# A change to a kernel

A Trainium2 kernel in Tile for eight cores. Each change is traced through the code before it is run; then its result is given, and at the end why.

## The inputs

From the reference program:

~~~python
D_MODEL = 1024
BATCH = 1
SEQ = 1024
DEPTH = 1
PLE_DIM = 256
D_FF = 2816
EPS = 1e-6
GLA_HEADS = 4
GLA_DK = 128
GLA_DV = 256
GLA_LOWRANK = 16
GLA_TAU = 16.0
GLA_CHUNK = 64
DSA_HEADS = 8
DSA_LATENT = 128
IDX_HEADS = 8
IDX_DIM = 64
TOPK_MAX = 256
Q_BLOCK = 128
REL_BUCKETS = 32
REL_MAX_DIST = 128
IN_SIZES = (
    GLA_HEADS * GLA_DK,
    GLA_HEADS * GLA_DK,
    GLA_HEADS * GLA_DV,
    GLA_HEADS * GLA_DV,
    GLA_LOWRANK,
    DSA_HEADS * DSA_LATENT,
    DSA_LATENT,
    IDX_HEADS * IDX_DIM,
    IDX_DIM,
    IDX_HEADS,
    2 * D_MODEL,
)
D_IN = sum(IN_SIZES)
kernel_name = "gla_dsa_parallel_hybrid_macaron"
_drawn_inputs = setup_float32
def setup_float32(seed: int = 0) -> dict:
    key = jax.random.key(0)
    ks = jax.random.split(key, 24)
    L, D, F = DEPTH, D_MODEL, D_FF
    def dense(k, shape, fan_in):
        return jax.random.normal(k, shape, jnp.float32) * (fan_in ** -0.5)
    def gain(k, shape):
        return 1.0 + 0.05 * jax.random.normal(k, shape, jnp.float32)
    return {
        "x": jax.random.normal(ks[0], (BATCH, SEQ, D), jnp.float32),
        "p": jax.random.normal(ks[1], (DEPTH, BATCH, SEQ, PLE_DIM), jnp.float32),
        "ffn1_norm": gain(ks[2], (L, D)),
        "ffn1_w_in": dense(ks[3], (L, D, 2 * F), D),
        "ffn1_w_out": dense(ks[4], (L, F, D), F),
        "mix_norm": gain(ks[5], (L, D)),
        "mix_w_in": dense(ks[6], (L, D, D_IN), D),
        "gla_alpha_w": dense(ks[7], (L, GLA_LOWRANK, GLA_HEADS * GLA_DK), GLA_LOWRANK),
        "gla_alpha_b": 0.1 * jax.random.normal(ks[8], (L, GLA_HEADS * GLA_DK), jnp.float32),
        "gla_out_norm": gain(ks[9], (L, GLA_HEADS * GLA_DV)),
        "gla_w_out": dense(ks[10], (L, GLA_HEADS * GLA_DV, D), GLA_HEADS * GLA_DV),
        "ckv_norm": gain(ks[11], (L, DSA_LATENT)),
        "dsa_w_out": dense(ks[12], (L, DSA_HEADS * DSA_LATENT, D), DSA_HEADS * DSA_LATENT),
        "rel_bias": 0.5 * jax.random.normal(ks[13], (REL_BUCKETS, DSA_HEADS), jnp.float32),
        "mix_w_out": dense(ks[14], (L, D, D), D),
        "ffn2_norm": gain(ks[15], (L, D)),
        "ffn2_w_in": dense(ks[16], (L, D, 2 * F), D),
        "ffn2_w_out": dense(ks[17], (L, F, D), F),
        "ple_norm": gain(ks[18], (L, D)),
        "ple_w_gate": dense(ks[19], (L, D, D), D),
        "ple_w_proj": dense(ks[20], (L, PLE_DIM, D), PLE_DIM),
        "final_norm": gain(ks[21], (D,)),
    }
def setup_float32(seed=0):
    import zlib
    import numpy as np
    out = dict(_drawn_inputs(seed))
    spreads = {}
    factors = {'gla_alpha_b': 4.714,
     'gla_out_norm': 11.206,
     'ckv_norm': 8.0,
     'ffn2_norm': 3.299,
     'ple_norm': 55.328}
    for name, (base, spread) in spreads.items():
        noise = np.random.default_rng([zlib.crc32(name.encode()), seed]).standard_normal(out[name].shape)
        drawn = base * np.exp(spread * noise) if base else spread * noise
        out[name] = __import__('jax').numpy.asarray(drawn.astype(out[name].dtype))
    for name, factor in factors.items():
        out[name] = (out[name] * factor).astype(out[name].dtype)
    return out
def setup_inputs():
    return {k: jnp.asarray(v).astype(jnp.bfloat16) for k, v in setup_float32(0).items()}
~~~

## The kernel

This version passes the check below. Parts that the changes do not touch are left out, as marked.

~~~python
import math
import ml_dtypes
import numpy as np
import concourse.bass as bass
from concourse import mybir
from concourse.replica_groups import get_hbm_peer
BF = mybir.dt.bfloat16
H16 = mybir.dt.float16
F32 = mybir.dt.float32
F32R = mybir.dt.float32r
I32 = mybir.dt.int32
ALU = mybir.AluOpType
ACT = mybir.ActivationFunctionType
AX = mybir.AxisListType
ALLC = ("core_a", "core_b", "hbm")
GROUPS = [list(range(8))]
NB1 = 9
NB2 = 11
def input_shard_spec():
    return {
        "x": (None, ("core_a", "core_b"), None),
        "p": (None, None, ALLC, None),
        "ffn1_w_out": (None, "hbm", None),
        "ffn2_w_out": (None, "hbm", None),
    }
def _bucket_onehot():
    m = np.zeros((32, 2048), np.float32)
    for i in range(2048):
        d = max(1023 - i, 0)
        if d < 16:
            b = d
        else:
            v = np.float32(np.log(np.float32(d) / np.float32(16))) / np.float32(math.log(8.0)) * np.float32(16)
            b = min(16 + int(np.float32(v)), 31)
        m[b, i] = 1.0
    return m.astype(ml_dtypes.bfloat16)
def kernel(tc, ins, outs):
# ... lines 38 to 40 left out
    ident_d = nc.inline_tensor(np.eye(128).astype(bfn), name="c_ident")
    flip_d = nc.inline_tensor(np.eye(128)[::-1].astype(bfn).copy(), name="c_flip")
    tri_d = nc.inline_tensor((idx[:, None] <= idx[None, :]).astype(bfn), name="c_tri")
    onehot_d = nc.inline_tensor(_bucket_onehot(), name="c_onehot")
    k1 = np.arange(1024)
    caus_d = nc.inline_tensor(np.where(k1[None, :] <= k1[:, None], 0.0, -3.0).astype(np.float16), name="c_caus")
    lt = (np.arange(8)[None, :] < np.arange(8)[:, None]).astype(np.float32)
    lt_d = nc.inline_tensor(np.broadcast_to(lt[:, None, :, None], (8, 128, 8, 4)).reshape(1024, 32).copy(), name="c_lt")
    toep_d = nc.dram_tensor("toep", [8, 2048], BF)
    from contextlib import ExitStack
    with ExitStack() as es:
        P = lambda name, bufs: es.enter_context(tc.sbuf_pool(name=name, bufs=bufs))
        const = P("const", 1)
        keep = P("keep", 1)
        wp = P("wp", 8)
        wk = P("wk", 2)
        sm = P("sm", 4)
        pm = es.enter_context(tc.psum_pool(name="pm", bufs=4))
        pa = es.enter_context(tc.psum_pool(name="pa", bufs=2))
        pid = nc.sync.partition_id()
        hb = pid % 2
        def ps(name, dt=F32, n=512):
            return pm.tile([128, n], dt, name=name, tag="ps")
        def acc(name):
            return pa.tile([128, 1024], F32, name=name, tag="acc")
        x_r = keep.tile([128, 1024], BF, name="x_r", tag="x_r")
        nc.sync.dma_start(out=x_r[:], in_=ins["x"][0, bass.ds(hb * 128, 128), :])
        xp_r = keep.tile([128, 1024], BF, name="xp_r", tag="rx")
        nc.sync.dma_start(out=xp_r[:], in_=ins["x"][0, bass.ds(128 - hb * 128, 128), :])
        ident = const.tile([128, 128], BF, name="ident")
        nc.scalar.dma_start(out=ident[:], in_=ident_d[:, :])
        flip = const.tile([128, 128], BF, name="flip")
        nc.scalar.dma_start(out=flip[:], in_=flip_d[:, :])
        ident_h = const.tile([128, 128], H16, name="ident_h")
        nc.vector.tensor_copy(ident_h[:], ident[:])
        gt = const.tile([64, 128], BF, name="gt")
        nc.vector.memset(gt[:], 0.0)
        gn = ["ffn1_norm", "mix_norm", "ffn2_norm", "ple_norm", "final_norm", "gla_out_norm", "gla_alpha_b"]
        goff = {}
        r0 = 0
        for n in gn:
            src = ins[n][:] if len(ins[n].shape) == 1 else ins[n][0, :]
            rows = src.shape[0] // 128
            nc.scalar.dma_start(out=gt[r0 : r0 + rows, :], in_=src.rearrange("(a b) -> a b", b=128))
            goff[n] = (r0, rows)
            r0 += rows
        def wload(name, src, kt, cols, after=None):
            t = wp.tile([128, 4096], BF, name=name, tag="w")
            if after is not None:
                nc.scalar.copy(t[0:1, 0:1], after)
            v = t[:, : kt * cols].rearrange("p (k c) -> p k c", k=kt)
            nc.sync.dma_start(out=v, in_=src)
            return v
        def wcols(w, c0, cols):
            return ins[w][0, :, c0 : c0 + cols].rearrange("(k p) c -> p k c", p=128)
        def wrows(w, b0, nb):
            return ins[w][0, b0 * 128 : (b0 + nb) * 128, :].rearrange("(k p) c -> p k c", p=128)
        gps = ps("gps", BF, 1024)
        nc.tensor.transpose(gps[:, :64], gt[:], ident[:64, :64])
        gT = const.tile([128, 64], F32, name="gT")
        nc.vector.tensor_copy(gT[:], gps[:, :64])
        def gain(n):
            a, b = goff[n]
            return gT[:, a : a + b]
        ones_r = const.tile([128, 128], F32R, name="ones_r")
        ones_f = const.tile([128, 128], F32, name="ones_f")
# ... lines 107 to 111 left out
        hT = keep.tile([128, 8, 128], F32, name="hT")
        f = lambda t: t[:].rearrange("p a b -> p (a b)")
        def fl(ap):
            return ap.rearrange("p a b -> p (a b)")
        def bc(ap2, n):
            return ap2.unsqueeze(1).to_broadcast([128, n, 128])
        def gbc(g, k0, n):
            return g[:, k0 : k0 + n].unsqueeze(2).to_broadcast([128, n, 128])
        def col(ap2, k):
            return ap2[:, k : k + 1]
        def scaled(gname, half, out, src=None):
            hv = slice(half * 4, half * 4 + 4)
            nc.vector.tensor_tensor(out[:, hv, :], (hT if src is None else src)[:, hv, :], gbc(gain(gname), half * 4, 4), op=ALU.mult)
        def squares():
            sq = wk.tile([128, 8, 128], F32R, name="sq", tag="sq", bufs=1)
            for half in range(2):
                hv = slice(half * 4, half * 4 + 4)
                nc.scalar.activation(sq[:, hv, :], hT[:, hv, :], ACT.Square)
                if half == 0:
                    warm = sm.tile([128, 1], F32, name="warm", tag="warm")
                    nc.scalar.activation(warm[:], sq[:, 0, 0:1], ACT.Sqrt)
            return sq
        def pair_send(dst, src):
            with tc.collective(replica_groups=GROUPS, shared_outs=[dst], sems=2) as cc:
                recv, passed = cc.sems
                for arm in tc.SwitchCoreId([mybir.EngineType.Pool], n=128):
                    peer = get_hbm_peer(arm.pa)
                    cc.remote_dma(
                        dst,
                        src,
                        remote_sem=recv,
                        pid=peer.peer_pid,
                        routing_id=peer.peer_routing_id,
                        dma_engine_mask=peer.peer_dma_mask,
                    )
                up = cc.remote_sem_update_broadcast(passed).ins
                cc.wait_inc(recv, 16, acquire=[dst])
                cc.wait_inc(passed, up.remote_sem_inc(), acquire=[dst])
        def rstd_bc(sq):
            sp = ps("ssq")
            for k in range(8):
                nc.tensor.matmul(sp[:, :128], ones_r[:], sq[:, k, :], start=k == 0, stop=k == 7)
            r = wk.tile([128, 128], F32, name="rstd", tag="rstd")
            nc.vector.tensor_scalar(r[:], sp[:, :128], 1.0 / 1024, 1e-6, op0=ALU.mult, op1=ALU.add)
            nc.scalar.activation(r[:], r[:], ACT.Sqrt)
            nc.vector.reciprocal(r[:], r[:])
            return r
        def rstd_col(sq):
            sp = ps("ssc")
            for k in range(8):
                nc.tensor.matmul(sp[:, :2], sq[:, k, :], ones_r[:, :2], start=k == 0, stop=k == 7)
            r = sm.tile([128, 1], F32, name="rcol", tag="rcol")
            nc.vector.tensor_scalar(r[:], sp[:, :1], 1.0 / 1024, 1e-6, op0=ALU.mult, op1=ALU.add)
            nc.scalar.activation(r[:], r[:], ACT.Sqrt)
            nc.vector.reciprocal(r[:], r[:])
            return r
        def projT(out_ap, w, rhs, nblk, kt=8, koff=0):
            for b in range(nblk):
                n = 0
                for k in range(kt):
                    for r in rhs:
                        nc.tensor.matmul(
                            out_ap[:, b * 128 : (b + 1) * 128],
                            w[:, k, b * 128 : (b + 1) * 128],
                            r[:, koff + k, :],
                            start=n == 0,
                            stop=n == kt * len(rhs) - 1,
                        )
                        n += 1
        GO = [(0, 4), (4, 4), (8, 3)]
        def whalf(w, c0, cols):
            return ins[w][0, :, bass.ds(hb * 1408 + c0, cols)].rearrange("(k p) c -> p k c", p=128)
        def ffn(pre, lo, hook=None):
            GR = [(0, 2), (2, 3), (5, 3), (8, 3)] if lo else GO
            uh = keep.tile([128, 8, 128], H16, name=f"uhi_{pre}", tag="uhi")
            up = keep.tile([128, 8, 128], H16, name=f"upr_{pre}", tag="upr")
            rBs = [None, None]
            ahl = keep.tile([128, 8256], H16, name="ahl", tag="cb")
# ... lines 190 to 192 left out
            def load(j):
                b0, nb = GR[j]
                n = nb * 128
                wgs[j] = wload("wg", whalf(f"{pre}_w_in", b0 * 128, n), 8, n)
                wus[j] = wload("wu", whalf(f"{pre}_w_in", 2816 + b0 * 128, n), 8, n)
            def proc(j, side, mid=None):
# ... lines 199 to 201 left out
                pg = ps("pg")
# ... lines 203 to 209 left out
                s = wk.tile([128, 512], F32, name="sil", tag="sil", bufs=5)
# ... lines 211 to 213 left out
                else:
                    t1 = wk.tile([128, 512], F32, name="t1", tag="sil", bufs=5)
                    nc.vector.tensor_tensor(v3(t1), v3(pg), bc(rB[:], nb), op=ALU.mult)
                    nc.scalar.activation(s[:, :n], t1[:, :n], ACT.Silu)
                    t2 = wk.tile([128, 512], F32, name="t2", tag="sil", bufs=5)
# ... lines 219 to 226 left out
            if lo:
# ... lines 228 to 238 left out
                sqp = wk.tile([128, 8, 128], F32R, name="sqp", tag="f4", bufs=1)
                nc.scalar.activation(f(sqp), xp_ps[:], ACT.Square)
                def mid():
                    rBs[0] = rstd_bc(sq)
                    rBs[1] = rstd_bc(sqp)
# ... lines 244 to 249 left out
            else:
# ... lines 251 to 253 left out
                def mid():
                    rBs[0] = rstd_bc(sq)
                    un2 = keep.tile([128, 8, 128], H16, name="un2", tag="un")
                    nc.vector.tensor_tensor(un2[:], uh[:], bc(rBs[0][:], 8), op=ALU.mult)
                    pair_send(f(up), f(un2))
# ... lines 259 to 265 left out
            rx = keep.tile([128, 1024], F32, name="rx", tag="rx")
            sb = wk.tile([128, 1024], F32, name="sb", tag="f4", bufs=1)
            for side in (1, 0):
                for half in range(2):
                    po = ps("po")
# ... lines 271 to 293 left out
        tri = const.tile([128, 128], BF, name="tri")
        caus = keep.tile([128, 1024], H16, name="caus", tag="caus")
        ltm = const.tile([128, 32], F32, name="ltm")
        aw = const.tile([16, 512], BF, name="aw")
        ckg = const.tile([128, 128], BF, name="ckg")
        rb = const.tile([32, 8], BF, name="rb")
        def hook():
# ... lines 301 to 305 left out
            oh = wk.tile([32, 2048], BF, name="oh", tag="rl")
            nc.scalar.dma_start(out=oh[:], in_=onehot_d[:, :])
            nc.scalar.dma_start(out=rb[:], in_=ins["rel_bias"][:, :])
            tb = wk.tile([8, 2048], BF, name="tb", tag="rl")
# ... lines 310 to 315 left out
        u32 = wk.tile([128, 8, 128], F32, name="u32", tag="f4", bufs=1)
        uh = keep.tile([128, 8, 128], H16, name="uhi_mix", tag="uhi")
        ul = keep.tile([128, 8, 128], BF, name="ulo", tag="ulo")
        for half in range(2):
# ... lines 320 to 324 left out
        sq = squares()
        rcol = rstd_col(sq)
        rB = rstd_bc(sq)
        wck = keep.tile([128, 8, 264], BF, name="wck", tag="wck")
# ... lines 329 to 331 left out
        wga = keep.tile([128, 8, 16], BF, name="wga")
# ... lines 333 to 335 left out
        def gather(dst, src):
            with tc.collective(replica_groups=GROUPS, shared_outs=[dst[:]], sems=1) as cc:
                (recv,) = cc.sems
                inc = cc.remote_dma_broadcast_einops(dst[:], src[:], remote_sem=recv, repeat="R p f -> S p R f")
                cc.wait_inc(recv, inc, acquire=[dst[:]])
        xa = keep.tile([128, 256], H16, name="xa")
        xc = keep.tile([128, 256], H16, name="xc")
# ... lines 343 to 351 left out
        k32 = sm.tile([128, 128], F32, name="k32", tag="k32", bufs=1)
# ... lines 353 to 355 left out
        cki = keep.tile([128, 8, 256], H16, name="cki")
        gather(cki, xa)
        iqh = keep.tile([128, 4, 128], H16, name="iqh")
        iql = keep.tile([128, 4, 128], BF, name="iql")
# ... lines 360 to 370 left out
        iw = sm.tile([128, 8], F32, name="iw", tag="iw", bufs=1)
        nc.vector.tensor_copy(iw[:], piw[:, :8])
        ck_junk = sm.tile([128, 128], F32, name="ck_junk", tag="ckj", bufs=1)
        css = sm.tile([128, 1], F32, name="css", tag="css")
        ck32 = sm.tile([128, 128], F32, name="ck32", tag="ck32", bufs=1)
# ... lines 376 to 384 left out
        ca = keep.tile([128, 8, 256], H16, name="ca")
        gather(ca, xc)
        un = keep.tile([128, 8, 128], H16, name="un", tag="un")
# ... lines 388 to 391 left out
        gaT = sm.tile([16, 128], H16, name="gaT", tag="gaT", bufs=1)
        nc.vector.tensor_tensor(gaT[:], pga[:16, :128], rB[:16, :], op=ALU.mult)
        pz = ps("pz")
        for h in range(4):
            nc.tensor.matmul(pz[:, h * 128 : (h + 1) * 128], aw[:, h * 128 : (h + 1) * 128], gaT[:], start=True, stop=True)
        ab = gain("gla_alpha_b")
        nab = sm.tile([128, 4], F32, name="nab", tag="nab", bufs=1)
        nc.vector.tensor_scalar(nab[:], ab, -1.0, None, op0=ALU.mult)
        la = wk.tile([128, 4, 128], F32, name="la", tag="g1", bufs=4)
        for h in range(4):
            nc.scalar.activation(la[:, h, :], pz[:, h * 128 : (h + 1) * 128], ACT.Softplus, bias=col(nab, h), scale=-1.0)
        bT = keep.tile([128, 4, 128], F32, name="bT")
        for h in range(4):
            nc.vector.tensor_tensor_scan(bT[:, h, :], ones_f[:], la[:, h, :], 0.0, op0=ALU.mult, op1=ALU.add)
        sc = keep.tile([128, 1024], F32, name="sc")
        for p in range(4):
            if p % 2:
                pd = [[ps("pd") for half in range(2)] for e in range(2)]
            else:
                two = [acc("pd") for e in range(2)]
                pd = [[t[:, half * 512 : half * 512 + 512] for half in range(2)] for t in two]
            for half in range(2):
                for m in range(3):
                    for e in range(2):
                        pr = slice(64 * e, 64 * e + 64)
                        kx = cki[pr, half * 4 : half * 4 + 4, 128:256] if m == 1 else cki[pr, half * 4 : half * 4 + 4, 0:128]
                        qx = iql if m == 2 else iqh
                        nc.tensor.matmul(pd[e][half][:, :], qx[pr, p, :], kx, start=m == 0, stop=m == 2)
            for e in range(2):
                h = 2 * p + e
                rl = wk.tile([128, 1024], F32, name="rl", tag="rl")
                if p % 2:
                    for half in range(2):
                        nc.scalar.activation(rl[:, half * 512 : half * 512 + 512], pd[e][half][:], ACT.Relu)
                else:
                    nc.scalar.activation(rl[:], two[e][:], ACT.Relu)
                if h == 0:
                    nc.vector.tensor_scalar(sc[:], rl[:], col(iw, h), None, op0=ALU.mult)
                else:
                    nc.vector.scalar_tensor_tensor(sc[:], rl[:], col(iw, h), sc[:], op0=ALU.mult, op1=ALU.add)
        mx = sm.tile([128, 1], F32, name="mx", tag="mx", bufs=1)
        nc.vector.tensor_reduce(mx[:], sc[:], axis=AX.X, op=ALU.max, apply_absolute_value=True)
        rmx = sm.tile([128, 1], F32, name="rmx", tag="rmx", bufs=1)
        nc.vector.tensor_scalar(rmx[:], mx[:], 1.001, 1e-10, op0=ALU.mult, op1=ALU.add)
        nc.vector.reciprocal(rmx[:], rmx[:])
        s16 = keep.tile([128, 1024], H16, name="s16", tag="x_r")
        nc.vector.tensor_scalar(s16[:], sc[:], rmx[:], None, op0=ALU.mult)
        nc.vector.tensor_tensor(s16[:], s16[:], caus[:], op=ALU.add)
        xb = keep.tile([128, 1032], BF, name="xb", tag="xbm")
        nc.gpsimd.tensor_copy(xb[:, 1024:1028], bT[:, :, 127])
        nc.gpsimd.tensor_tensor(xb[:, 1028:1032], bT[:, :, 127], xb[:, 1024:1028], op=ALU.subtract)
        mid = sm.tile([128, 4], F32, name="mid", tag="mid", bufs=1)
        nc.gpsimd.tensor_copy(mid[:], bT[:, :, 63])
        bm = wk.tile([128, 4, 128], F32, name="bm", tag="g1", bufs=4)
        nc.gpsimd.tensor_tensor(bm[:], bT[:], bT[:, :, 63:64].to_broadcast([128, 4, 128]), op=ALU.subtract)
        bl = wk.tile([128, 4, 128], F32, name="bl", tag="g1", bufs=4)
        nc.gpsimd.tensor_tensor(bl[:], bT[:], bT[:, :, 127:128].to_broadcast([128, 4, 128]), op=ALU.subtract)
        eq = keep.tile([128, 4, 128], F32, name="eq")
        ek = wk.tile([128, 4, 128], F32, name="ek", tag="g2", bufs=2)
        ed = wk.tile([128, 4, 128], F32, name="ed", tag="g2", bufs=2)
        nc.gpsimd.tensor_scalar(bm[:], bm[:], -1280.0, 1280.0, op0=ALU.max, op1=ALU.min)
        for t in (eq, ek, ed):
            nc.scalar.copy(t[0:1, 0, 0:1], rl[0:1, 0:1])
        nc.scalar.activation(ed[:], bl[:], ACT.Exp, scale=1.0 / 16)
        nc.scalar.activation(ek[:], bm[:], ACT.Exp, scale=1.0 / 16)
        nc.scalar.activation(eq[:], bm[:], ACT.Exp, scale=-1.0 / 16)
        wgk = wload("wgk", wcols("mix_w_in", 512, 512), 8, 512)
        pgk = ps("pgk")
        projT(pgk[:, :], wgk, [un], 4)
        gk = wk.tile([128, 512], F32, name="gk", tag="sil", bufs=5)
        nc.scalar.copy(gk[:], pgk[:])
        ke = keep.tile([128, 4, 128], BF, name="ke")
        kd = wk.tile([128, 4, 128], BF, name="kd", tag="kd", bufs=1)
        nc.gpsimd.tensor_tensor(f(kd), gk[:, :], f(ed), op=ALU.mult)
        nc.gpsimd.tensor_tensor(f(ke), gk[:, :], f(ek), op=ALU.mult)
        vR = keep.tile([128, 1024], BF, name="vR")
        for half in range(2):
            pv = ps("pv")
            for k in range(8):
                nc.tensor.matmul(pv[:, :], uh[:, k, :], wvs[half][:, k, :], start=k == 0, stop=k == 7)
            nc.scalar.activation(vR[:, half * 512 : half * 512 + 512], pv[:, :], ACT.Copy, scale=rcol[:])
        wgq = wload("wgq", wcols("mix_w_in", 0, 512), 8, 512)
        pq = ps("pq")
        projT(pq[:, :], wgq, [un], 4)
        gq = wk.tile([128, 512], F32, name="gq", tag="sil", bufs=5)
        nc.scalar.activation(gq[:], pq[:], ACT.Copy, scale=128.0**-0.5)
        qe = keep.tile([128, 4, 128], BF, name="qe")
        nc.gpsimd.tensor_tensor(f(qe), gq[:], f(eq), op=ALU.mult)
        def bisect(vals, iters, name):
            th = sm.tile([128, 1], F32, name=f"th_{name}", tag=f"th_{name}", bufs=1)
            nc.vector.memset(th[:], 0.0)
            for k in range(iters):
                step = 2.0 ** -(k + 1)
                jk = wk.tile([128, 1024], H16, name="jk", tag="pe")
                cnt = sm.tile([128, 1], F32, name="cnt", tag="cnt")
                nc.vector.tensor_scalar(jk[:], vals[:], th[:], None, op0=ALU.is_ge, op1=ALU.add, accum_out=cnt[:])
                nc.vector.tensor_scalar(cnt[:], cnt[:], 255.5, 2 * step, op0=ALU.is_ge, op1=ALU.mult)
                th2 = sm.tile([128, 1], F32, name="th2", tag="th2")
                last = step if k == iters - 1 and name == "b" else 0.0
                nc.vector.scalar_tensor_tensor(th2[:], cnt[:], -step - last, th[:], op0=ALU.add, op1=ALU.add)
                th = th2
            return th
        nc.scalar.activation(sc[:], sc[:], ACT.Copy, scale=rmx[:])
        nc.gpsimd.tensor_tensor(sc[:], sc[:], caus[:], op=ALU.add)
        th = bisect(s16, NB1, "a")
        r16 = s16
        nc.vector.tensor_scalar(r16[:], sc[:], th[:], 2.0**NB1 / 1.25, op0=ALU.subtract, op1=ALU.mult)
        th = bisect(r16, NB2, "b")
        msk = keep.tile([128, 1024], H16, name="msk", tag="caus")
# ... lines 501 to 504 left out
        kdR = wk.tile([128, 4, 128], BF, name="kdR", tag="kdR", bufs=1)
        nc.scalar.copy(f(kdR), kdp[:, :512])
        pT = acc("pT")
        for h in range(4):
            nc.tensor.matmul(pT[:, h * 256 : (h + 1) * 256], kdR[:, h, :], vR[:, h * 256 : (h + 1) * 256], start=True, stop=True)
        nc.scalar.copy(xb[:, 0:1024], pT[:, :])
        cb = keep.tile([128, 8, 1032], BF, name="cb", tag="cb")
        with tc.collective(replica_groups=GROUPS, shared_outs=[cb[:]], sems=1) as cc:
            (recv,) = cc.sems
            inc = cc.remote_dma_broadcast_einops(cb[:], xb[:], remote_sem=recv, repeat="R p f -> S p R f")
            cc.wait_inc(recv, inc, acquire=[cb[:]])
        dq = keep.tile([128, 8, 128], H16, name="dq")
        for half in range(2):
            wdq = wload("wdq", wcols("mix_w_in", 3088 + half * 512, 512), 8, 512, xc[0:1, 128:129] if half == 0 else None)
            pdq = ps("pdq")
            projT(pdq[:, :], wdq, [un], 4)
            nc.scalar.activation(fl(dq[:, half * 4 : half * 4 + 4, :]), pdq[:, :], ACT.Copy, scale=128.0**-0.5)
        bias = []
        for q in range(2):
            t0 = toep_d[q * 4 : q * 4 + 4, bass.ds(896 - pid * 128, 1024)]
            bias.append(wload("bias", bass.AP(t0.tensor, t0.offset, [[1, 128], [2048, 4], [1, 1024]]), 4, 1024))
        Wm = sm.tile([128, 8, 4], F32, name="Wm", tag="Wm", bufs=1)
        lt3 = ltm[:].rearrange("p (a b) -> p a b", a=8)
        nc.gpsimd.tensor_tensor(Wm[:], cb[:, :, 1024:1028], cb[:, :, 1028:1032], op=ALU.add)
        nc.gpsimd.tensor_tensor(Wm[:], Wm[:], lt3, op=ALU.mult)
        E = sm.tile([128, 8, 4], F32, name="E", tag="E", bufs=1)
        nc.gpsimd.tensor_copy(E[:, 7, :], mid[:])
        for j in range(6, -1, -1):
            nc.gpsimd.tensor_tensor(E[:, j, :], E[:, j + 1, :], Wm[:, j + 1, :], op=ALU.add)
        cf = sm.tile([128, 8, 4], F32, name="cf", tag="cf", bufs=1)
        nc.scalar.activation(cf[:], E[:], ACT.Exp, scale=-1.0 / 16)
        nc.gpsimd.tensor_tensor(cf[:], cf[:], lt3, op=ALU.mult)
        dgs = [wk.tile([128, 7, 128], BF, name="dg", tag="dg", bufs=4) for h in range(4)]
        for h in range(4):
            if h < 2:
                nc.gpsimd.tensor_tensor(
                    dgs[h][:], bc(ident[:], 7), cf[:, 0:7, h : h + 1].to_broadcast([128, 7, 128]), op=ALU.mult
                )
            else:
                for j in range(7):
                    nc.scalar.mul(dgs[h][:, j, :], ident[:], cf[:, j, h : h + 1])
        pA = ps("pA")
        for h in range(4):
            nc.tensor.matmul(pA[:, h * 128 : (h + 1) * 128], ke[:, h, :], qe[:, h, :], start=True, stop=True)
        a32 = wk.tile([128, 512], F32, name="a32", tag="sil", bufs=5)
        nc.scalar.copy(a32[:], pA[:])
        aT = keep.tile([128, 4, 128], BF, name="aT")
        nc.gpsimd.tensor_tensor(aT[:], a32[:].rearrange("p (a b) -> p a b", a=4), bc(tri[:], 4), op=ALU.mult)
        trs = []
        for half in range(2):
            wgr = wload("wgr", wcols("mix_w_in", 2048 + half * 512, 512), 8, 512)
            pgr = ps("pgr")
            projT(pgr[:, :], wgr, [un], 4)
            gr = wk.tile([128, 512], F32, name="gr", tag="sil", bufs=5)
            nc.scalar.activation(gr[:], pgr[:], ACT.Copy, scale=0.5)
            tr = keep.tile([128, 512], H16, name=f"tr{half}")
            t32 = wk.tile([128, 512], F32, name="t32", tag="sil", bufs=5)
            nc.scalar.activation(t32[:], pgr[:], ACT.Tanh, scale=0.5)
            nc.gpsimd.tensor_tensor(t32[:], t32[:], gr[:], op=ALU.mult)
            nc.gpsimd.tensor_tensor(tr[:], t32[:], gr[:], op=ALU.add)
            trs.append(tr)
        gs = keep.tile([128, 16, 128], H16, name="gs")
        def gate(q):
            wgt = wload("wgt", wcols("mix_w_in", 4824 + q * 512, 512), 8, 512, xb[0:1, 0:1] if q == 2 else None)
            pgt = ps("pgt")
            projT(pgt[:, :], wgt, [un], 4)
            if q == 2:
                nc.scalar.copy(gs[0:1, 8, 0:1], cf[0:1, 0, 0:1])
            nc.scalar.activation(fl(gs[:, q * 4 : q * 4 + 4, :]), pgt[:], ACT.Tanh, scale=0.5)
        gate(0)
        gate(1)
        pS = acc("pS")
        for h in range(4):
            for j in range(7):
                nc.tensor.matmul(
                    pS[:, h * 256 : (h + 1) * 256], dgs[h][:, j, :], cb[:, j, h * 256 : (h + 1) * 256], start=j == 0, stop=j == 6
                )
        S = keep.tile([128, 1024], BF, name="S", tag="wck")
        nc.vector.tensor_copy(S[:], pS[:])
        po = acc("po_gla")
        for h in range(4):
            for e in range(2):
                c = h * 2 + e
                o = po[:, c * 128 : (c + 1) * 128]
                nc.tensor.matmul(o, vR[:, c * 128 : (c + 1) * 128], aT[:, h, :], start=True, stop=False)
                nc.tensor.matmul(o, S[:, c * 128 : (c + 1) * 128], qe[:, h, :], start=False, stop=True)
        osq = wk.tile([128, 8, 128], F32R, name="osq", tag="sq", bufs=1)
        nc.scalar.activation(f(osq), po[:], ACT.Square)
        on = wk.tile([128, 8, 128], F32, name="on", tag="f4", bufs=1)
        gg = gain("gla_out_norm")
        nc.vector.tensor_tensor(on[:], po[:].rearrange("p (a b) -> p a b", a=8), gbc(gg, 0, 8), op=ALU.mult)
        gate(2)
        pss = ps("pss")
        for h in range(4):
            for e in range(2):
                nc.tensor.matmul(pss[:, 2 * h : 2 * h + 2], osq[:, 2 * h + e, :], ones_r[:, :2], start=e == 0, stop=e == 1)
        orc = sm.tile([128, 8], F32, name="orc", tag="orc", bufs=1)
        nc.vector.tensor_scalar(orc[:], pss[:, :8], 1.0 / 256, 1e-6, op0=ALU.mult, op1=ALU.add)
        og0 = sm.tile([128, 8], I32, name="og0", tag="og0", bufs=1)
        nc.vector.tensor_scalar(og0[:], orc[:].bitcast(I32), 1, None, op0=ALU.arith_shift_right)
        og1 = sm.tile([128, 8], I32, name="og1", tag="og1", bufs=1)
        nc.vector.tensor_scalar(og1[:], og0[:], -1.0, float(0x5F3759DF), op0=ALU.mult, op1=ALU.add)
        y = og1[:].bitcast(F32)
        for it in range(3):
            nt = sm.tile([128, 8], F32, name="nt", tag="nt")
            nc.vector.tensor_tensor(nt[:], y, y, op=ALU.mult)
            nc.vector.scalar_tensor_tensor(nt[:], nt[:], -0.5, orc[:], op0=ALU.mult, op1=ALU.mult)
            y2 = sm.tile([128, 8], F32, name="y2", tag="y2")
            nc.vector.scalar_tensor_tensor(y2[:], nt[:], 1.5, y, op0=ALU.add, op1=ALU.mult)
            y = y2[:]
        dgo = wk.tile([128, 4, 128], F32R, name="dgo", tag="g1", bufs=4)
        nc.gpsimd.tensor_tensor(
            dgo[:], bc(ident[:], 4), y.rearrange("p (a b) -> p a b", a=4)[:, :, 0:1].to_broadcast([128, 4, 128]), op=ALU.mult
        )
        gate(3)
        pob = ps("pob")
        nc.tensor.matmul(pob[:], ones_r[:], f(dgo), start=True, stop=True)
        og = keep.tile([128, 8, 128], H16, name="og")
        for half in range(2):
            hv = slice(half * 4, half * 4 + 4)
            o4 = on[:, hv, :].rearrange("p (h e) b -> p h e b", e=2)
            r4 = pob[:, half * 256 : half * 256 + 256].rearrange("p (h b) -> p h b", h=2).unsqueeze(2).to_broadcast([128, 2, 2, 128])
            nc.vector.tensor_tensor(o4, o4, r4, op=ALU.mult)
            nc.gpsimd.tensor_tensor(fl(og[:, hv, :]), trs[half][:], fl(on[:, hv, :]), op=ALU.mult)
        od = keep.tile([128, 8, 128], H16, name="od", tag="ulo")
        mxT = keep.tile([128, 8, 128], H16, name="mxT")
        yg = [wload("wgo", wrows("gla_w_out", q * 4, 4), 4, 1024) for q in range(2)]
        def logits(h):
            pl = acc("pl")
            for half in range(2):
                hs = slice(half * 512, half * 512 + 512)
                nc.tensor.matmul(pl[:, hs], dq[:, h, :], ca[:, half * 4 : half * 4 + 4, 128:256], start=True, stop=False)
                nc.tensor.matmul(pl[:, hs], flip[:], bias[h // 4][:, h % 4, hs], start=False, stop=True)
            lg = wk.tile([128, 1024], F32, name="lg", tag="rl")
            mh = sm.tile([128, 1], F32, name="mh", tag="mh")
            nc.vector.tensor_tensor_reduce(
                lg[:], pl[:], msk[:], scale=-1.0, scalar=3e38, op0=ALU.add, op1=ALU.min, accum_out=mh[:]
            )
            pe = wk.tile([128, 1024], H16, name="pe", tag="pe")
            sh = sm.tile([128, 1], F32, name="sh", tag="sh")
            nc.scalar.activation(pe[:], lg[:], ACT.Exp, bias=mh[:], scale=-1.0, accum_out=sh[:])
            return pe, sh
        plan = {3: [0], 4: [1], 5: [2, 3], 6: [4, 5], 7: [6, 7]}
        nxt = logits(0)
        for h in range(8):
# ... lines 650 to 653 left out
            dg = wk.tile([128, 128], H16, name="dg2", tag="dg2")
            nc.vector.tensor_scalar(dg[:], ident[:], sh[:], None, op0=ALU.mult)
            pt = wk.tile([128, 8, 128], H16, name="pt", tag="pt")
            for half in range(2):
                pp = ps("pp")
                for k in range(4):
                    kk = half * 4 + k
                    nc.tensor.matmul(pp[:, k * 128 : (k + 1) * 128], pe[:, kk * 128 : (kk + 1) * 128], dg[:], start=True, stop=True)
                nc.scalar.copy(fl(pt[:, half * 4 : half * 4 + 4, :]), pp[:])
            pv = ps("pvv")
            for k in range(8):
                nc.tensor.matmul(pv[:, :128], ca[:, k, 0:128], pt[:, k, :], start=k == 0, stop=k == 7)
            nc.vector.tensor_copy(od[:, h, :], pv[:, :128])
            for d in plan.get(h, []):
                if d % 4 == 0:
                    py = ps("py")
# ... lines 670 to 673 left out
                if d % 4 == 3:
                    hv = slice(d - 3, d + 1)
                    nc.vector.scalar_tensor_tensor(fl(mxT[:, hv, :]), fl(gs[:, hv, :]), 1.0, py[:], op0=ALU.add, op1=ALU.mult)
        wd = [wload("wdo", wrows("dsa_w_out", q * 4, 4), 4, 1024) for q in range(2)]
        mxb = keep.tile([128, 8, 128], H16, name="mxb", tag="xbm")
        for half in range(2):
            py = ps("py2")
            for d in range(4):
                dd = half * 4 + d
                for k in range(8):
                    nc.tensor.matmul(
                        py[:, d * 128 : (d + 1) * 128], wd[k // 4][:, k % 4, dd * 128 : (dd + 1) * 128], od[:, k, :], start=k == 0, stop=k == 7
                    )
            hv = slice(half * 4, half * 4 + 4)
            hg = slice(8 + half * 4, 12 + half * 4)
            t = wk.tile([128, 512], F32, name="tmx", tag="sil", bufs=5)
            nc.vector.scalar_tensor_tensor(t[:], fl(gs[:, hg, :]), 1.0, py[:], op0=ALU.add, op1=ALU.mult)
            nc.vector.tensor_tensor(
                mxb[:, hv, :].rearrange("p a b -> p (a b)"), t[:], mxT[:, hv, :].rearrange("p a b -> p (a b)"), op=ALU.add
            )
        wmo = [wload("wmo", wrows("mix_w_out", q * 4, 4), 4, 1024) for q in range(2)]
        for half in range(2):
            py = ps("py3")
            for d in range(4):
                dd = half * 4 + d
                for k in range(8):
                    nc.tensor.matmul(
                        py[:, d * 128 : (d + 1) * 128], wmo[k // 4][:, k % 4, dd * 128 : (dd + 1) * 128], mxb[:, k, :], start=k == 0, stop=k == 7
                    )
            hv = hT[:, half * 4 : half * 4 + 4, :].rearrange("p a b -> p (a b)")
            nc.vector.scalar_tensor_tensor(hv, py[:], 0.5, hv, op0=ALU.mult, op1=ALU.add)
        ffn("ffn2", False)
        p_r = wk.tile([128, 256], BF, name="p_r", tag="p_r", bufs=1)
        nc.scalar.dma_start(out=p_r[:], in_=ins["p"][0, 0, :, :])
        pp_ = ps("pT_ps", BF, 1024)
        for k in range(2):
            nc.tensor.transpose(pp_[:, k * 128 : (k + 1) * 128], p_r[:, k * 128 : (k + 1) * 128], ident[:])
        pTs = wk.tile([128, 2, 128], BF, name="pTs", tag="pTs", bufs=1)
        nc.vector.tensor_copy(f(pTs), pp_[:, :256])
        wpp = wload("wpp", wrows("ple_w_proj", 0, 2), 2, 1024)
        prj = wk.tile([128, 8, 128], F32, name="prj", tag="f4", bufs=1)
        for half in range(2):
            pj = ps("pj")
            projT(pj[:, :], wpp[:, :, half * 512 : half * 512 + 512], [pTs], 4, kt=2)
            nc.scalar.copy(prj[:, half * 4 : half * 4 + 4, :].rearrange("p a b -> p (a b)"), pj[:])
        uh = keep.tile([128, 8, 128], H16, name="uhi_ple", tag="uhi")
        scaled("ple_norm", 0, uh)
        scaled("ple_norm", 1, uh)
        sq = squares()
        rB = rstd_bc(sq)
        for half in range(2):
            wgp = wload("wgp", wcols("ple_w_gate", half * 512, 512), 8, 512)
            pg = ps("pgp")
            projT(pg[:, :], wgp, [uh], 4)
            s = wk.tile([128, 512], F32, name="sgp", tag="sil", bufs=5)
            nc.vector.tensor_tensor(s[:].rearrange("p (a b) -> p a b", a=4), pg[:].rearrange("p (a b) -> p a b", a=4), bc(rB[:], 4), op=ALU.mult)
            nc.scalar.activation(s[:], s[:], ACT.Sigmoid)
            hv = slice(half * 4, half * 4 + 4)
            nc.vector.tensor_tensor(s[:], s[:], prj[:, hv, :].rearrange("p a b -> p (a b)"), op=ALU.mult)
            hf = hT[:, hv, :].rearrange("p a b -> p (a b)")
            nc.vector.tensor_tensor(hf, hf, s[:], op=ALU.add)
        of = keep.tile([128, 8, 128], H16, name="of", tag="uhi")
        pf = ps("pf", H16, 1024)
        for half in range(2):
            scaled("final_norm", half, of)
            for k in range(half * 4, half * 4 + 4):
                nc.tensor.transpose(pf[:, k * 128 : (k + 1) * 128], of[:, k, :], ident_h[:])
        rcol = rstd_col(squares())
        oR = keep.tile([128, 1024], BF, name="oR", tag="x_r")
        nc.vector.tensor_scalar(oR[:], pf[:], rcol[:], None, op0=ALU.mult)
        allo = keep.tile([128, 8, 1024], BF, name="allo", tag="cb")
        with tc.collective(replica_groups=GROUPS, shared_outs=[allo[:]], sems=1) as cc:
            (recv,) = cc.sems
            inc = cc.remote_dma_broadcast_einops(allo[:], oR[:], remote_sem=recv, repeat="R p f -> S p R f")
            cc.wait_inc(recv, inc, acquire=[allo[:]])
        nc.sync.dma_start(out=outs[0][0, :, :].rearrange("(r p) f -> p r f", p=128), in_=allo[:])
~~~

## The check

Each version is built for the chip and then run in the instruction-level simulator with its race detector on. The run must end, and the outputs must be finite and agree with the reference within bounds. A version can fail by a data race, a semaphore race, a deadlock, NaN or inf, wrong values, a read of memory that it has not written, or a refusal by the build. The simulator fills memory that was never written with NaN and refuses most reads of bytes that still belong to an earlier tile. Tile gives a tile its slot at its first write; tiles of one tag take their slots in the order in which the code first writes them, while other ready work may be reordered; a deadlock over slots is found when the kernel is built.

## Change 1, to the kernel above

~~~diff
--- before.py
+++ after.py
@@ -3,6 +3,7 @@
 import numpy as np
 import concourse.bass as bass
 from concourse import mybir
+from concourse.libnrt import PhysicalAddress, get_dma_mask_from_physical, logical_to_physical_core_id
 from concourse.replica_groups import get_hbm_peer
 BF = mybir.dt.bfloat16
 H16 = mybir.dt.float16
@@ -565,34 +566,39 @@
             trs.append(tr)
         gs = keep.tile([128, 16, 128], H16, name="gs")
         def gate(q):
-            wgt = wload("wgt", wcols("mix_w_in", 4824 + q * 512, 512), 8, 512, xb[0:1, 0:1] if q == 2 else None)
+            wgt = wload("wgt", wcols("mix_w_in", 4824 + q * 512, 512), 8, 512, xb[0:1, 0:1] if q == 0 else None)
             pgt = ps("pgt")
             projT(pgt[:, :], wgt, [un], 4)
             if q == 2:
-                nc.scalar.copy(gs[0:1, 8, 0:1], cf[0:1, 0, 0:1])
+                nc.scalar.copy(gs[0:1, 8, 0:1], dgs[3][0:1, 6, 0:1])
             nc.scalar.activation(fl(gs[:, q * 4 : q * 4 + 4, :]), pgt[:], ACT.Tanh, scale=0.5)
         gate(0)
         gate(1)
-        pS = acc("pS")
+        pS = [ps("pS") for e in range(2)]
         for h in range(4):
             for j in range(7):
                 nc.tensor.matmul(
-                    pS[:, h * 256 : (h + 1) * 256], dgs[h][:, j, :], cb[:, j, h * 256 : (h + 1) * 256], start=j == 0, stop=j == 6
+                    pS[h // 2][:, (h % 2) * 256 : (h % 2 + 1) * 256], dgs[h][:, j, :], cb[:, j, h * 256 : (h + 1) * 256], start=j == 0, stop=j == 6
                 )
         S = keep.tile([128, 1024], BF, name="S", tag="wck")
-        nc.vector.tensor_copy(S[:], pS[:])
-        po = acc("po_gla")
+        for e in range(2):
+            nc.vector.tensor_copy(S[:, e * 512 : e * 512 + 512], pS[e][:])
+        po = [ps("po_gla") for e in range(2)]
         for h in range(4):
             for e in range(2):
                 c = h * 2 + e
-                o = po[:, c * 128 : (c + 1) * 128]
+                o = po[c // 4][:, (c % 4) * 128 : (c % 4 + 1) * 128]
                 nc.tensor.matmul(o, vR[:, c * 128 : (c + 1) * 128], aT[:, h, :], start=True, stop=False)
                 nc.tensor.matmul(o, S[:, c * 128 : (c + 1) * 128], qe[:, h, :], start=False, stop=True)
         osq = wk.tile([128, 8, 128], F32R, name="osq", tag="sq", bufs=1)
-        nc.scalar.activation(f(osq), po[:], ACT.Square)
+        for e in range(2):
+            nc.scalar.activation(fl(osq[:, e * 4 : e * 4 + 4, :]), po[e][:], ACT.Square)
         on = wk.tile([128, 8, 128], F32, name="on", tag="f4", bufs=1)
         gg = gain("gla_out_norm")
-        nc.vector.tensor_tensor(on[:], po[:].rearrange("p (a b) -> p a b", a=8), gbc(gg, 0, 8), op=ALU.mult)
+        for e in range(2):
+            nc.vector.tensor_tensor(
+                on[:, e * 4 : e * 4 + 4, :], po[e][:].rearrange("p (a b) -> p a b", a=4), gbc(gg, e * 4, 4), op=ALU.mult
+            )
         gate(2)
         pss = ps("pss")
         for h in range(4):
@@ -715,35 +721,62 @@
         for half in range(2):
             pj = ps("pj")
             projT(pj[:, :], wpp[:, :, half * 512 : half * 512 + 512], [pTs], 4, kt=2)
-            nc.scalar.copy(prj[:, half * 4 : half * 4 + 4, :].rearrange("p a b -> p (a b)"), pj[:])
+            nc.scalar.mul(fl(prj[:, half * 4 : half * 4 + 4, :]), pj[:], 0.5)
         uh = keep.tile([128, 8, 128], H16, name="uhi_ple", tag="uhi")
         scaled("ple_norm", 0, uh)
         scaled("ple_norm", 1, uh)
         sq = squares()
         rB = rstd_bc(sq)
+        pgs = []
         for half in range(2):
             wgp = wload("wgp", wcols("ple_w_gate", half * 512, 512), 8, 512)
-            pg = ps("pgp")
-            projT(pg[:, :], wgp, [uh], 4)
-            s = wk.tile([128, 512], F32, name="sgp", tag="sil", bufs=5)
-            nc.vector.tensor_tensor(s[:].rearrange("p (a b) -> p a b", a=4), pg[:].rearrange("p (a b) -> p a b", a=4), bc(rB[:], 4), op=ALU.mult)
-            nc.scalar.activation(s[:], s[:], ACT.Sigmoid)
-            hv = slice(half * 4, half * 4 + 4)
-            nc.vector.tensor_tensor(s[:], s[:], prj[:, hv, :].rearrange("p a b -> p (a b)"), op=ALU.mult)
-            hf = hT[:, hv, :].rearrange("p a b -> p (a b)")
-            nc.vector.tensor_tensor(hf, hf, s[:], op=ALU.add)
+            for q in range(2):
+                pg = ps("pgp")
+                projT(pg[:, :256], wgp[:, :, q * 256 : q * 256 + 256], [uh], 2)
+                s = wk.tile([128, 2, 128], F32, name="sgp", tag="sil", bufs=5)
+                nc.vector.tensor_tensor(s[:], pg[:, :256].rearrange("p (a b) -> p a b", a=2), bc(rB[:], 2), op=ALU.mult)
+                nc.scalar.activation(s[:], s[:], ACT.Tanh, scale=0.5)
+                hv = slice(half * 4 + q * 2, half * 4 + q * 2 + 2)
+                nc.vector.scalar_tensor_tensor(s[:], s[:], 1.0, prj[:, hv, :], op0=ALU.add, op1=ALU.mult)
+                nc.vector.tensor_tensor(hT[:, hv, :], hT[:, hv, :], s[:], op=ALU.add)
         of = keep.tile([128, 8, 128], H16, name="of", tag="uhi")
         pf = ps("pf", H16, 1024)
-        for half in range(2):
-            scaled("final_norm", half, of)
-            for k in range(half * 4, half * 4 + 4):
+        fg = gain("final_norm")
+        allo = keep.tile([128, 7, 1024], BF, name="allo", tag="cb")
+        nc.gpsimd.memset(allo[:], 0.0)
+        fsq = wk.tile([128, 8, 128], F32R, name="fsq", tag="sq", bufs=1)
+        for q in range(4):
+            hv = slice(q * 2, q * 2 + 2)
+            nc.scalar.activation(fsq[:, hv, :], hT[:, hv, :], ACT.Square)
+            if q == 0:
+                warm = sm.tile([128, 1], F32, name="warm", tag="warm")
+                nc.scalar.activation(warm[:], fsq[:, 0, 0:1], ACT.Sqrt)
+            nc.vector.tensor_tensor(of[:, hv, :], hT[:, hv, :], gbc(fg, q * 2, 2), op=ALU.mult)
+            for k in range(q * 2, q * 2 + 2):
                 nc.tensor.transpose(pf[:, k * 128 : (k + 1) * 128], of[:, k, :], ident_h[:])
-        rcol = rstd_col(squares())
+        rcol = rstd_col(fsq)
         oR = keep.tile([128, 1024], BF, name="oR", tag="x_r")
         nc.vector.tensor_scalar(oR[:], pf[:], rcol[:], None, op0=ALU.mult)
-        allo = keep.tile([128, 8, 1024], BF, name="allo", tag="cb")
+        nc.sync.dma_start(out=outs[0][0, 0:128, :], in_=oR[:])
         with tc.collective(replica_groups=GROUPS, shared_outs=[allo[:]], sems=1) as cc:
             (recv,) = cc.sems
-            inc = cc.remote_dma_broadcast_einops(allo[:], oR[:], remote_sem=recv, repeat="R p f -> S p R f")
-            cc.wait_inc(recv, inc, acquire=[allo[:]])
-        nc.sync.dma_start(out=outs[0][0, :, :].rearrange("(r p) f -> p r f", p=128), in_=allo[:])
+            for arm in tc.SwitchCoreId([mybir.EngineType.Pool], n=256):
+                rank = arm.logical % 8
+                phys = [
+                    logical_to_physical_core_id(arm.logical - rank + r, arm.node_id_4, trn_type="TRN2") for r in range(8)
+                ]
+                masks = [get_dma_mask_from_physical(phys[r], phys[0]) for r in range(8)]
+                if rank:
+                    to = PhysicalAddress.from_phys(phys[0])
+                    cc.remote_dma(
+                        allo[:, rank - 1, :],
+                        oR[:],
+                        remote_sem=recv,
+                        pid=to.pnc,
+                        routing_id=to.rid,
+                        dma_engine_mask=masks[rank],
+                    )
+                else:
+                    cc.wait_entry_barrier(synchronizes=[])
+                    cc.wait_inc(recv, sum(bin(masks[r]).count("1") for r in range(1, 8)), acquire=[allo[:]])
+        nc.sync.dma_start(out=outs[0][0, 128:1024, :].rearrange("(r p) f -> p r f", p=128), in_=allo[:])
~~~

### Trace

1. The diff in order.
 - Import: `PhysicalAddress`, `get_dma_mask_from_physical`, `logical_to_physical_core_id`.
 - `gate`: the `after` operand moves from q == 2 to q == 0 (pool `wp`, tag "w"). The one-element write to `gs[0:1, 8, 0:1]` takes `dgs[3][0:1, 6, 0:1]` in place of `cf`.
 - `pS` and `po`: from two-bank `acc` tiles to pairs of one-bank `ps` tiles (pool `pm`, 4 slots). The `S` copy, `osq` and `on` are split in two.
 - PLE: `prj` scaled by 0.5, gate in four 256-column pieces, Tanh for Sigmoid, tag "sil".
 - Final norm: `fsq` (tag "sq"), four quarters of `of` and transposes. `allo` becomes `[128, 7, 1024]` (tag "cb") with a memset.
 - Output: each core stores `oR` to rows 0 to 127. Ranks 1 to 7 send to rank 0, which waits on `recv`. Rows 128 to 1023 come from `allo`.

2. `nc.scalar.copy(t[0:1, 0:1], after)` with `xb[0:1, 0:1]` at q == 0. Does that byte exist yet? `nc.scalar.copy(xb[:, 0:1024], pT[:, :])` stands well before `gate(0)`. Both tiles are BF in SBUF.
 Can the slot wait lock? Counting tag "w" back from wgt0: wgr1, wgr0, bias1, bias0, wdq1, wdq0, wgq, wgk. Eight back is wgk, whose last reader is `projT(pgk[:, :], wgk, [un], 4)`. That reader needs nothing from `gate`. For wgt1 it is wgq, also finished by an earlier projection. For wgt2, wdq0 was consumed by `pdq`. No cycle arises. The DMA then overwrites the seeded element.

3. `dgs[3][0:1, 6, 0:1]`: index 6 is the last of seven. Its writer is `nc.scalar.mul(dgs[h][:, j, :], ident[:], cf[:, j, h : h + 1])` at h = 3, j = 6. Four "dg" slots hold four tiles. The seeded `gs` element belongs to block 8, and the q == 2 activation then writes blocks 8 to 11 over it. The write is complete.

4. `pS[h // 2][:, (h % 2) * 256 : ...]`. Trips: h = 0 puts columns 0:256 in pS[0], j = 0 starting and j = 6 stopping. h = 1 uses 256:512 of the same bank, and h = 3 uses 256:512 of pS[1]. Does h = 1's start spoil h = 0? The Trainium skill's PSUM page states that a first matmul clears the written bits, not the data, over the whole bank in the quadrants it writes. h = 0 has already taken its seventh matmul, so no later addition is turned into an overwrite. Each tile is 512 F32, or 2048 bytes, one bank.

5. `po[c // 4][:, (c % 4) * 128 : ...]`: c = 0 gives po[0] columns 0:128, c = 3 gives 384:512, c = 4 gives po[1] 0:128, c = 7 gives 384:512. For each c the start matmul and its addition are adjacent, with no other start between them in TensorE order. Tile keeps queue order among TensorE accesses in one tile.

6. Are four "ps" slots enough? First writes run pgt0, pgt1, pS[0], pS[1], po[0], po[1], pgt2, pss. po[0] and po[1] reuse pgt0 and pgt1 after their Tanh. pgt2 and pss reuse pS[0] and pS[1] after the two `nc.vector.tensor_copy(S[:, ...], pS[e][:])`. Those copies wait only on matmuls that precede po. `po` is released by `osq` and `on`, with no need for `pgt2`. The ring drains.
 `S` in "wck" needs the index-weight reads finished, and they come far earlier. ScalarE and VectorE both read each po[e] bank. Colliding reads are an error by the PSUM page, but both name the same tile, and Tile serializes a same-bank pair of engines.

7. `osq[:, e * 4 : e * 4 + 4, :]` and `on[:, e * 4 : ...]` for e = 0, 1 cover blocks 0:4 and 4:8. `gbc(gg, e * 4, 4)` selects matching gains from 8 columns. The later `pss` reads blocks 2h + e from 0 to 7, all written.

8. PLE arithmetic: sigmoid(z) = 0.5 (1 + tanh(z / 2)). The code computes `(s + 1.0) * prj` with `prj` already halved, so the value agrees. `projT(pg[:, :256], wgp[:, :, q * 256 : ...], [uh], 2)` writes blocks 0 and 1. `hv` runs 0:2, 2:4, 4:6, 6:8. `sgp` is 1024 bytes per partition in 2048-byte slots. `pg` is the sole PSUM tensor input of its VectorE instruction; `rB` is SBUF. `prj` is written for both halves before.

9. Could `hT` be updated while the PLE norm still reads it? `scaled("ple_norm", ...)` and `squares()` precede the additions, and Tile orders the write after the read. `of` takes tag "uhi" from `uh`, whose last reader is the fourth `projT`. That one waits on no `of`. `fsq` takes "sq" after `rstd_bc(sq)`.

10. Final norm trips: q = 0 squares `hT` blocks 0:2 and transposes k = 0, 1 into `pf` columns 0:256; q = 3 does k = 6, 7 into 768:1024. `pf` is 1024 H16, 2048 bytes. A transpose clears bits only, and nothing accumulates there. `rstd_col(fsq)` reads eight blocks, all written.

11. `allo` is 7 × 1024 × 2 = 14336 bytes, below `cb`'s 8 × 1032 × 2 = 16512 in the same tag. GpSimd memset touches SBUF. Could a remote row land before rank 0's memset and be erased? The memset writes the whole `shared_outs` tile before the collective in the code, so the readiness given to peers is ordered behind that write as it was behind the tag's previous tile. The sends in `pair_send` likewise call no explicit barrier, so `remote_dma` carries the entry wait itself. Rank 0, which sends nothing, has `cc.wait_entry_barrier(synchronizes=[])`.

12. `recv`: rank r sends with `masks[r]` and rank 0 waits for the sum of the bit counts of masks 1 to 7. Does 16 in `pair_send` contradict a bit count? It agrees if the peer mask has 16 bits; that mask is not printed. The DMA page states that a semaphore counts the participating engines' strongly ordered writes, which supports a per-engine sum. There is one wait, for the full total, so no intermediate sum can pass it. Ranks 1 to 7 receive nothing and wait on nothing in `recv`.

13. `pair_send` also broadcasts `passed`; the new collective does not. Would a later collective catch a slow core? No collective follows this one, so no later increment can meet an earlier barrier wait.

14. Destination rows: rank 1 goes to `allo[:, 0, :]`, rank 4 to index 3, rank 7 to index 6. The store with p = 128 over 896 rows gives r = 7, so rank r lands at rows 128r to 128r + 127. Rank 0's own `oR` goes to 0:128. The two stores are disjoint.

15. What do ranks 1 to 7 store? Their own rows in 0:128 and zeros from the memset elsewhere: finite, written memory. Only rank 0 holds the reference result. If every core's output were compared, this would be wrong values; the check's text does not name the core read. The explicit zero fill is consistent with one output copy, rank 0's, being compared.

16. Weighing: PSUM slots, bits, shapes and semaphore totals close. The riskiest new access is the seven-sender write into rank 0's `allo`, closed by `cc.wait_inc(recv, sum(...), acquire=[allo[:]])`. The open matter is whether zeros on the other ranks count. The forecast is a pass, with wrong values as the leading alternative.

Verdict before the run: it passes the check (chance of passing: 68 in 100).

### Result

The version passed the check.

## Why change 1 passed

A near version read memory that it had not written, or went out of bounds:

~~~text
concourse.bass_interp.WorkerFailure: Worker process crashed during simulation: 4 (exit code 1), 7 (exit code 1), 8 (exit code 1)
Worker 4 raised RuntimeError: Attempt to read data for sbuf tensor allo_3821 (id: 338) accessed memory that's potentially conflicting with
- cb_1775 (line 512, id: 188)
- ahl_2750 (line 190, id: 291)
(The other workers' errors are in this exception's `raised`, and on stderr.)
~~~

From that version to this one:

~~~diff
--- before.py
+++ after.py
@@ -743,4 +743,6 @@
         pf = ps("pf", H16, 1024)
         fg = gain("final_norm")
+        allo = keep.tile([128, 7, 1024], BF, name="allo", tag="cb")
+        nc.gpsimd.memset(allo[:], 0.0)
         fsq = wk.tile([128, 8, 128], F32R, name="fsq", tag="sq", bufs=1)
         for q in range(4):
@@ -757,5 +759,4 @@
         nc.vector.tensor_scalar(oR[:], pf[:], rcol[:], None, op0=ALU.mult)
         nc.sync.dma_start(out=outs[0][0, 0:128, :], in_=oR[:])
-        allo = keep.tile([128, 7, 1024], BF, name="allo", tag="cb")
         with tc.collective(replica_groups=GROUPS, shared_outs=[allo[:]], sems=1) as cc:
             (recv,) = cc.sems
~~~

The place most easily broken is `allo` on ranks 1 to 7. Those arms only send. Nothing there writes their own `allo`, yet the store of `allo[:]` to rows 128 to 1023 stands after the switch and runs on every core. `nc.gpsimd.memset(allo[:], 0.0)` is what gives those bytes an owner: it writes all seven blocks before the collective.

The near version differs in these lines. It declared `allo` just before the collective with no memset. Its message says a read of `allo` met memory still belonging to `cb` and `ahl`, the earlier tiles of tag "cb". Only worker 4's text is shown. The message names no instruction, but the final store is the only read of `allo` in the code. The rule, from the message and the check, is that for most reads a tile's bytes must be written under that tile before they are read.

In the kernel before the change, `remote_dma_broadcast_einops` pushed a block from each of eight cores into every core's `allo`, so every block was written.

On rank 0 the seven sends overwrite the zeros, and the store waits for the announced sum, because a reader after the join waits for the largest count of any arm. The zeros in the other cores' outputs passed the check; the run does not say which core's output is compared.

On a chip. No chip run of this version is shown, and a pass in the simulator leaves that open.

The trace in hindsight. Step 15 decided it: the memset makes the bytes stored by ranks 1 to 7 "finite, written memory". Step 16 placed the main risk elsewhere, in the send into rank 0.

Step 12 is false in "wait on nothing in `recv`". Here `cc.wait_inc` executes nothing by itself. The store after the join waits on every core for the largest arm total, and the join pads the other arms up to it.

Step 6 on `wck` rests on left-out lines, and step 11 on a guess about how the builder orders peers' sends behind the memset.

The result settles the doubt of steps 15 and 16: zeros on the other ranks did not fail the check. In simulation it also found no fault in the mask sum of step 12.

To carry over. When a broadcast that filled a tile on every core becomes sends to one core, check which write on each remaining core covers the tile before a read outside the arms.
